# A change to a kernel

A Trainium2 kernel in raw Bass. Each change is traced through the code before it is run; then its result is given, and at the end why.

## The inputs

From the reference program:

~~~python
D_MODEL = 1024
BATCH = 1
SEQ = 1024
DEPTH = 1
RWKV_HEADS = 8
RWKV_HEAD_DIM = 64
RWKV_WIDTH = RWKV_HEADS * RWKV_HEAD_DIM
DECAY_LORA = 64
AAA_LORA = 64
MV_LORA = 32
GATE_LORA = 128
GN_EPS = 64e-5
SG_GROUPS = 8
SG_GROUP_DIM = 64
SG_WIDTH = SG_GROUPS * SG_GROUP_DIM
SG_CHUNK = 128
RWKV_COLS = 3 * RWKV_WIDTH + DECAY_LORA + AAA_LORA + GATE_LORA
SG_COLS = 2 * SG_WIDTH
GATE_COLS = 2 * D_MODEL
IN_COLS = RWKV_COLS + SG_COLS + GATE_COLS
N_EXPERTS = 16
N_EXPERT_GROUPS = 4
EXPERTS_PER_GROUP = N_EXPERTS // N_EXPERT_GROUPS
TOP_K = 2
D_FF_EXPERT = 512
MOE_BLOCK = 128
LN_EPS = 1e-5
DEEPNORM_ALPHA = (2 * DEPTH) ** 0.25
DEEPNORM_BETA = (8 * DEPTH) ** -0.25
kernel_name = 'hybrid_rwkv7_spatialgate_grouped_moe_deepnorm'
_drawn_inputs = setup_inputs
def setup_inputs(seed: int = 0) -> dict:
    key = jax.random.key(seed)
    ks = iter(jax.random.split(key, 40))
    def nrm(shape, scale):
        return jax.random.normal(next(ks), shape, jnp.float32) * scale
    def unif(shape, lo, hi):
        return jax.random.uniform(next(ks), shape, jnp.float32, lo, hi)
    L, D, W, S = DEPTH, D_MODEL, RWKV_WIDTH, SG_WIDTH
    return {
        'x': nrm((BATCH, SEQ, D), 1.0),
        'c': nrm((BATCH, D), 1.0),
        'w_mod': nrm((L, D, 6 * D), 0.5 * D ** -0.5),
        'b_mod': nrm((L, 6 * D), 0.01),
        'w_in': nrm((L, D, IN_COLS), D ** -0.5),
        'rwkv_mu': unif((L, RWKV_COLS), 0.0, 1.0),
        'w0': unif((L, W), -5.0, 0.0),
        'w2': nrm((L, DECAY_LORA, W), 0.5 * DECAY_LORA ** -0.5),
        'a0': nrm((L, W), 0.1),
        'a2': nrm((L, AAA_LORA, W), AAA_LORA ** -0.5),
        'g2': nrm((L, GATE_LORA, W), GATE_LORA ** -0.5),
        'k_k': 0.85 + nrm((L, W), 0.05),
        'k_a': 1.0 + nrm((L, W), 0.05),
        'r_k': nrm((L, RWKV_HEADS, RWKV_HEAD_DIM), 0.1),
        'gn_g': 1.0 + nrm((L, W), 0.05),
        'gn_b': nrm((L, W), 0.01),
        'vm0': nrm((L - 1, W), 0.1),
        'vm1': nrm((L - 1, W, MV_LORA), W ** -0.5),
        'vm2': nrm((L - 1, MV_LORA, W), MV_LORA ** -0.5),
        'sg_ln_g': 1.0 + nrm((L, S), 0.05),
        'sg_ln_b': nrm((L, S), 0.01),
        'w_s': nrm((L, SG_GROUPS, SG_CHUNK, SG_CHUNK), SG_CHUNK ** -0.5),
        'b_s': 1.0 + nrm((L, SG_GROUPS, SG_CHUNK), 0.05),
        'w_branch_a': nrm((L, W, D), W ** -0.5),
        'w_branch_b': nrm((L, S, D), S ** -0.5),
        'w_out': nrm((L, D, D), DEEPNORM_BETA * D ** -0.5),
        'ln1_g': 1.0 + nrm((L, D), 0.05),
        'ln1_b': nrm((L, D), 0.01),
        'router_w': nrm((D, N_EXPERTS), D ** -0.5),
        'router_b': nrm((N_EXPERTS,), 0.01),
        'e_gate': nrm((L, N_EXPERTS, D, D_FF_EXPERT), D ** -0.5),
        'e_up': nrm((L, N_EXPERTS, D, D_FF_EXPERT), D ** -0.5),
        'e_down': nrm((L, N_EXPERTS, D_FF_EXPERT, D), DEEPNORM_BETA * D_FF_EXPERT ** -0.5),
        'ln2_g': 1.0 + nrm((L, D), 0.05),
        'ln2_b': nrm((L, D), 0.01),
    }
def setup_inputs(seed=0):
    import zlib
    import numpy as np
    out = dict(_drawn_inputs(seed))
    spreads = {}
    factors = {'a0': 2.75,
     'gn_b': 4.354,
     'sg_ln_g': 2.706,
     'sg_ln_b': 14.574,
     'ln2_b': 5.709,
     'gn_g': 3.354}
    for name, (base, spread) in spreads.items():
        noise = np.random.default_rng([zlib.crc32(name.encode()), seed]).standard_normal(out[name].shape)
        drawn = base * np.exp(spread * noise) if base else spread * noise
        out[name] = __import__('jax').numpy.asarray(drawn.astype(out[name].dtype))
    for name, factor in factors.items():
        out[name] = (out[name] * factor).astype(out[name].dtype)
    return out
~~~

## The kernel

This version passes the check below. Parts that the changes do not touch are left out, as marked.

~~~python
from contextlib import ExitStack
import numpy as np
import concourse.bass as bass
from concourse import mybir
F32 = mybir.dt.float32
F32R = mybir.dt.float32r
I32 = mybir.dt.int32
U32 = mybir.dt.uint32
ALU = mybir.AluOpType
ACT = mybir.ActivationFunctionType
AX = mybir.AxisListType
ds = bass.ds
P = 128
D = 1024
T = 1024
KC = D // P
NT = T // P
W = 512
NP = W // P
C = 64
NC = T // C
E = 16
# ... lines 23 to 27 left out
ALPHA = 2.0 ** 0.25
# ... lines 29 to 44 left out
Z_V, Z_U, Z_GATE = 14, 18, 22
# ... lines 46 to 72 left out
def build(nc, a, out):
# ... lines 74 to 78 left out
    n2_d = nc.dram_tensor("n2_scratch", (T, D), F32, kind="Internal").ap()
    slot_d = nc.dram_tensor("slot_scratch", ((NB + 2) * P, 1), I32, kind="Internal").ap()
    ys_d = nc.dram_tensor("ys_scratch", ((NB + 1) * P, D), F32, kind="Internal").ap()
    with ExitStack() as top:
        sems = {}
        def sem(name):
            if name not in sems:
                sems[name] = nc.alloc_semaphore(name=name)
            return sems[name]
        def phase_ends(keep=()):
            nc.clear_and_free_semaphores([x for n, x in sems.items() if n not in keep])
            for n in [n for n in sems if n not in keep]:
                del sems[n]
            nc.all_engine_barrier()
        def tiles(stack):
            def sb(name, shape, dt=F32):
                return stack.enter_context(nc.sbuf_tensor(name, shape, dt))
            return sb
        sb = tiles(top)
        ps = top.enter_context(nc.psum_tensor("ps", [P, 8, 512], F32))
# ... lines 99 to 105 left out
        def row(name):
            s, n = ROWS[name]
            return a["rows"][s:s + n].partition_broadcast(P)
        def bank(b, n=512):
            return ps[:, b, 0:n]
        def banks(b):
            return ps[:, b:b + 2, :].rearrange("p a n -> p (a n)")
        with ExitStack() as mixer:
            msb = tiles(mixer)
            gate1b = msb("gate1b", [P, D])
# ... lines 116 to 144 stand in the diff
            with ExitStack() as e:
                env["weights"] = expert_weights(tiles(e), env)
                with ExitStack() as s:
                    route(tiles(s), env, logits, dest, wts, bounds, slot_d)
                    phase_ends(keep=[n for n in sems if n.startswith("e_w")])
                with ExitStack() as s:
                    run_experts(tiles(s), env, bounds, slot_d, n2_d, ys_d, gate2_d)
                    phase_ends()
            with ExitStack() as s:
                combine(tiles(s), env, rt, x1_d, dest, wts, ys_d, out)
                phase_ends()
def project_and_gate(sb, env, yb_d, gate2_d):
    nc, a, ps, k, col, row, bank, banks, sem = (env[n] for n in ("nc", "a", "ps", "k", "col", "row", "bank", "banks", "sem"))
    modc, hT, ring, gate1b = env["modc"], env["hT"], env["ring"], env["gate1b"]
    rt, at, bt, kt, vt = (env[n] for n in ("rt", "at", "bt", "kt", "vt"))
# ... lines 160 to 166 stand in the diff
    cond = sb("cond", [P, KC])
    mod_w = sb("mod_w", [P, 3, 2 * D])
# ... lines 169 to 175 left out
    consts_in, x_in, x_norm, x_turned = sem("consts_in"), [sem("x_in0"), sem("x_in1")], sem("x_norm"), sem("x_turned")
    x_stats, x_rstd, h_evac, h_ready = sem("x_stats"), sem("x_rstd"), sem("h_evac"), sem("h_ready")
    w_in_slot = [sem(f"w_slot{i}") for i in range(4)]
    mod_slot = [sem(f"mod_slot{i}") for i in range(3)]
    cond_ready, mod_acc, mod_mm, mod_ready = sem("cond_ready"), sem("mod_acc"), sem("mod_mm"), sem("mod_ready")
    v_mm, v_gelu, v_var, v_rstd, v_norm, v_scaled = (sem(n) for n in ("v_mm", "v_gelu", "v_var", "v_rstd", "v_norm", "v_scaled"))
    u_mm, u_gelu, s_mm, s_read, yb_ready = (sem(n) for n in ("u_mm", "u_gelu", "s_mm", "s_read", "yb_ready"))
    yb_out, dve_chain, pool_chain, gate2_out = [sem("yb_out0"), sem("yb_out1")], sem("dve_chain0"), sem("pool_chain0"), sem("gate2_out")
    rows_in = sem("rows_in")
# ... lines 185 to 187 left out
    with nc.Block() as block:
        @block.sync
        def _(sp):
# ... lines 191 to 193 left out
            def load_mod(n):
                if n >= 3:
                    sp.wait_ge(mod_acc, n - 2)
                j, kc = divmod(n, KC)
                sp.dma_start(mod_w[:, n % 3, :], a["w_mod"][kc * P:(kc + 1) * P, j * 2 * D:(j + 1) * 2 * D]).then_inc(mod_slot[n % 3], 16)
            for n in range(KC):
                load_mod(n)
            for n, g in enumerate((Z_V, Z_V + 2, Z_U, Z_U + 2)):
# ... lines 202 to 207 stand in the diff
        @block.scalar
        def _(act):
            for i in range(NT):
                if i >= 2:
                    act.wait_ge(x_norm, i - 1)
                act.dma_start(xs[:, i % 2, :], a["x"][i * P:(i + 1) * P, :]).then_inc(x_in[i % 2], 16)
                if i == 0:
                    act.dma_start(gateb, row("gate1")).then_inc(rows_in, 16)
                    act.dma_start(gate2b, row("gate2")).then_inc(rows_in, 16)
# ... lines 217 to 225 left out
                if i >= 1:
                    act.wait_ge(x_turned, i)
                    act.copy(hT[:, :, (i - 1) * P:i * P], banks(2 * ((i - 1) % 2)).rearrange("p (k t) -> p k t", k=KC)).then_inc(h_evac, 1)
            act.wait_ge(x_turned, NT)
            act.copy(hT[:, :, (NT - 1) * P:], banks(2 * ((NT - 1) % 2)).rearrange("p (k t) -> p k t", k=KC)).then_inc(h_evac, 1)
            act.wait_ge(mod_ready, 1)
            act.wait_ge(h_evac, NT)
            for kc in range(1, KC, 2):
                act.activation(hT[:, kc, :], hT[:, kc, :], ACT.Identity, bias=modc[:, 0, kc:kc + 1], scale=modc[:, 1, kc:kc + 1]).then_inc(h_ready, 1)
            for i in range(NT):
# ... lines 236 to 246 stand in the diff
            for p in range(NP):
                act.wait_ge(yb_ready, p + 1)
                act.dma_start(yb_d[p], yb[:, p % 2, :]).then_inc(yb_out[p % 2], 16)
            act.wait_ge(mod_ready, 2)
            act.dma_start(gate2_d, gate2b).then_inc(gate2_out, 16)
        @block.vector
        def _(dve):
# ... lines 254 to 258 left out
            def mod_row(n):
                j, kc = divmod(n, KC)
                dve.wait_ge(mod_slot[n % 3], 16 * (n // 3 + 1))
                if kc == 0:
                    dve.tensor_scalar(macc[j], mod_w[:, n % 3, :], cond[:, kc:kc + 1], None, ALU.mult).then_inc(mod_acc, 1)
                else:
                    dve.wait_ge(mod_acc, n)
                    dve.scalar_tensor_tensor(out=macc[j], in0=mod_w[:, n % 3, :], scalar=cond[:, kc:kc + 1], in1=macc[j],
                                             op0=ALU.mult, op1=ALU.add).then_inc(mod_acc, 1)
            def mod_column(i, name, plus, src):
                return dve.scalar_tensor_tensor(out=modc[:, i, :], in0=src, scalar=plus,
                                                in1=env["cols"][:, COLS[name][0]:COLS[name][0] + KC], op0=ALU.add, op1=ALU.add)
# ... lines 271 to 284 left out
            dve.wait_ge(mod_mm, 1)
            mod_column(0, "shift1", 0.0, ps[:, 4, 0:KC])
            mod_column(1, "scale1", 1.0, ps[:, 4, KC:2 * KC]).then_inc(mod_ready, 1)
            dve.wait_ge(mod_ready, 1)
            dve.wait_ge(h_evac, NT)
            for kc in range(0, KC, 2):
                dve.tensor_scalar(hT[:, kc, :], hT[:, kc, :], modc[:, 1, kc:kc + 1], modc[:, 0, kc:kc + 1], ALU.mult, ALU.add).then_inc(h_ready, 1)
            for i in range(NT):
# ... lines 293 to 296 left out
                mod_row(KC + i)
# ... lines 298 to 303 left out
            for i in range(NT):
# ... lines 305 to 310 stand in the diff
                    dve.wait_ge(yb_out[p % 2], 16)
                dve.wait_ge(rows_in, 112)
                dve.tensor_tensor(yb[:, p % 2, :].rearrange("p (n t) -> p n t", t=P), banks(4 + 2 * (p % 2)).rearrange("p (n t) -> p n t", t=P),
# ... lines 314 to 326 stand in the diff
            pool.wait_ge(consts_in, 48)
# ... lines 328 to 334 left out
        def _(pe):
# ... lines 336 to 344 left out
            def mod_columns(j, at_, b, c0):
                for c in range(KC):
                    ins = pe.matmul(ps[:, b, c0 + c:c0 + c + 1], macc[j][:, at_ + c * P:at_ + (c + 1) * P], k["ones"][:, 0:1], start=True, stop=True)
                return ins
            def mod_row(j, at_, b):
                for h in range(2):
                    ins = pe.matmul(bank(b + h), k["ones"], macc[j][:, at_ + h * 512:at_ + (h + 1) * 512], start=True, stop=True)
                return ins
            pe.wait_ge(mod_acc, KC)
            mod_columns(0, 0, 4, 0)
            mod_columns(0, D, 4, KC).then_inc(mod_mm, 1)
# ... lines 356 to 359 left out
            for i in range(NT):
                if i >= 4:
                    pe.wait_ge(v_gelu, i - 3)
                for half in range(2):
                    for kc in range(KC):
                        ins = pe.matmul(ps[:, i % 4, half * 256:half * 256 + 256], hT[:, kc, i * P:(i + 1) * P], z_w[half][:, :, kc, :],
                                        start=(kc == 0), stop=(kc == KC - 1))
                ins.then_inc(v_mm, 1)
            def mix(p):
                pe.wait_ge(v_scaled, NT)
# ... lines 370 to 377 stand in the diff
                        ins = pe.matmul(ps[64 * h:64 * h + 64, 4 + 2 * (p % 2) + i // 4, (i % 4) * P:(i % 4 + 1) * P],
                                        vg[:, i, 64 * g:64 * g + 64], wst[:, g, :], start=True, stop=True)
                ins.then_inc(s_mm, 1)
            for p in range(NP):
                n = 2 + p // 2
                weights_here(pe, n)
                for h in range(2):
                    m = 2 * p + h
                    pe.wait_ge(v_gelu, NT)
                    if m >= 4:
                        pe.wait_ge(u_gelu, m - 3)
# ... lines 389 to 403 stand in the diff
    reset = sb("reset", [P, T])
    zraw = sb("zraw", [P, 2, T + 1])
    dz = sb("dz", [P, T])
    wa = sb("wa", [P, T])
# ... lines 408 to 419 left out
    S = {n: sem(n) for n in names}
    w_slot = [sem(f"p_w_slot{i}") for i in range(3)]
    g_out, b_out = sem("p_g_out"), sem("p_b_out")
    NZ = 14
    dst_of = [None, None] + [t for p in range(NP) for t in ((rt, p), (kt, p), (vt, p))]
    with nc.Block() as block:
        @block.sync
        def _(sp):
            sp.dma_start(reset[:], a["chunk_start"]).then_inc(S["p_reset_in"], 16)
# ... lines 429 to 435 stand in the diff
            for p in range(NP):
# ... lines 437 to 592 left out
def run_recurrence(sb, env, gates_d, ys_d):
    nc, a, ps, k, col, row, bank, banks, sem = (env[n] for n in ("nc", "a", "ps", "k", "col", "row", "bank", "banks", "sem"))
    hT, ring, rt, at, bt, kt, vt, pc = (env[n] for n in ("hT", "ring", "rt", "at", "bt", "kt", "vt", "pc"))
# ... lines 596 to 601 left out
    S = {n: sem("c_" + n) for n in names}
    gw = [sem("c_gw0"), sem("c_gw1")]
# ... lines 604 to 622 left out
    def chunk(t, c, h):
        return t[64 * h:64 * h + 64, :, ds(c * C, C)]
    def decay(c, h):
        return pc[64 * h:64 * h + 64, :, ds(c, 1)].to_broadcast([64, NP, C])
    with nc.Block() as block:
        @block.sync
        def _(sp):
# ... lines 630 to 642 stand in the diff
            with sp.Fori(0, NI - 1) as i:
                for q in range(2):
# ... lines 645 to 650 left out
            sp.wait_ge(zeros_out, 16)
        @block.gpsimd
# ... lines 653 to 662 stand in the diff
                for h in range(2):
                    ins = pool.tensor_copy(diag(m["abd"], h), chunk(at, c, h))
                ins.then_inc(S["abd"], 1)
                pool.wait_ge(S["abd"], c + 2)
                pool.wait_ge(S["v_tr"], c + 1)
                for h in range(2):
# ... lines 669 to 675 stand in the diff
                ins.then_inc(S["bhbd"], 1)
                pool.wait_ge(S["bhbd"], c + 2)
                pool.wait_ge(S["xraw"], c + 2)
                pool.wait_ge(S["Z_mm"], 3 * c + 1)
# ... lines 680 to 686 stand in the diff
            with pool.Fori(0, NC) as c:
                body(c)
# ... lines 689 to 702 stand in the diff
                    ins.then_inc(S[n], 1)
                def evac(b, ready, value, dst, done):
                    act.wait_ge(S[ready], value + 1)
                    act.copy(dst[:], quads(b)).then_inc(S[done], 1)
# ... lines 707 to 724 left out
                        sigmoid(c, 0)
                act.wait_ge(S["r4_mm"], c + 2)
# ... lines 727 to 733 stand in the diff
                ins.then_inc(S["yout"], 1)
            with act.Fori(0, NC) as c:
                body(c)
# ... lines 737 to 743 stand in the diff
                    ins = dve.tensor_copy(diag(m["bbd"], h), chunk(bt, c, h))
                ins.then_inc(S["bbd"], 1)
                dve.wait_ge(S["kh_tr"], c + 1)
                for h in range(2):
                    ins = dve.tensor_tensor(diag(m["khbd"], h), chunk(kt, c, h), decay(c, h), ALU.mult)
                ins.then_inc(S["khbd"], 1)
                def masked(b, ready, dst, name, done):
                    dve.wait_ge(S[ready], c + 2)
                    dve.tensor_tensor(dst[:], quads(b), mask(name), ALU.mult).then_inc(S[done], 1)
# ... lines 753 to 756 left out
                dve.tensor_tensor(m["R"][:], m["Y"][:], mask("ident"), ALU.add).then_inc(S["R1"], 1)
# ... lines 758 to 767 left out
                dve.tensor_tensor(m["R"][:], m["R"][:], quads(5), ALU.add).then_inc(S["R2"], 1)
                dve.wait_ge(S["r4_mm"], c + 2)
                dve.wait_ge(S["R2"], c + 2)
                dve.tensor_tensor(m["R"][:], m["R"][:], quads(0), ALU.add).then_inc(S["R4"], 1)
# ... lines 772 to 777 left out
                    dve.tensor_tensor(m["R"][:], m["R"][:], quads(3), ALU.add).then_inc(S["R"], 1)
# ... lines 779 to 782 left out
                dve.tensor_tensor(m["S"][:], SPC[:], quads(0), ALU.add).then_inc(S["S"], 1)
            with dve.Fori(0, NC) as c:
                body(c)
# ... lines 786 to 792 stand in the diff
                    for n, (x, y) in enumerate(pairs):
# ... lines 794 to 798 left out
                ins.then_inc(S[done], 1)
            def body(c, q):
                def gate_products():
                    pe.wait_ge(gw[q], 16 * turns[0])
                    for h in range(2):
# ... lines 804 to 810 stand in the diff
                work = gate_products()
# ... lines 812 to 863 left out
                each(4, [("S", "rbd"), (U, "RB"), ("V", "RK")], "y_mm")
                fill(16)
            turns = [None]
            with pe.Fori(0, NI) as i:
# ... lines 868 to 879 stand in the diff
    tmp = sb("tmp", [P, T])
    eps = sb("eps", [P, 1])
    norm_after = {0: 0, 1: 1, 3: 2, 5: 3}
    names = ("w_b w_a yb_in gg_in0 gg_in1 bo_in0 bo_in1 mean_mm var_mm yc sq sd gn ya pb_mm pa_mm mb ma chain pchain "
             "gin0 gin1 eps").split()
    S = {n: sem("x_" + n) for n in names}
    wo_hi = yb[:].rearrange("p q (a n) -> p (q a) n", a=2)
    wo_in = {n: sem("o_" + n) for n in ("o_in", "o2_in")}
# ... lines 888 to 894 stand in the diff
                    sp.wait_ge(S["mb"], min(n - 1, KC))
# ... lines 896 to 904 stand in the diff
        @block.scalar
        def _(act):
            act.wait_ge(S["eps"], 1)
            for p in range(NP):
                if p >= 2:
                    act.wait_ge(S["ya"], p - 1)
                act.dma_start(gg[:, p % 2, :], g_d[p]).then_inc(S[f"gg_in{p % 2}"], 16)
                act.dma_start(bo[:, p % 2, :], bonus_d[p]).then_inc(S[f"bo_in{p % 2}"], 16)
                if p >= 1:
                    act.wait_ge(S["var_mm"], p)
                    act.activation(sq[:, (p - 1) % 2, :], banks(2), ACT.Sqrt, bias=eps[:]).then_inc(S["sd"], 1)
            act.wait_ge(S["var_mm"], NP)
            act.activation(sq[:, (NP - 1) % 2, :], banks(2), ACT.Sqrt, bias=eps[:]).then_inc(S["sd"], 1)
        @block.gpsimd
        def _(pool):
            def square(p):
                pool.wait_ge(S["yc"], p + 1)
                if p >= 2:
                    pool.wait_ge(S["gn"], p - 1)
                pool.tensor_tensor(sq[:, p % 2, :], yc[:, p % 2, :], yc[:, p % 2, :], ALU.mult).then_inc(S["sq"], 1)
# ... lines 925 to 936 left out
        def _(dve):
# ... lines 938 to 950 left out
                dve.tensor_tensor(yc[:, p % 2, :], rt[:, p, :], banks(0), ALU.subtract).then_inc(S["yc"], 1)
# ... lines 952 to 964 left out
            for j in range(KC):
                dve.wait_ge(S["pa_mm"], j + 1)
                dve.wait_ge(S[f"gin{j % 2}"], 16 * ((KC + j) // 2 + 1))
                dve.tensor_tensor(tmp[:], banks(4 + 2 * (j % 2)), gs[:, j % 2, :], ALU.mult).then_inc(S["ma"], 1)
                dve.wait_ge(S["ma"], j + 1)
                dve.wait_ge(S["mb"], KC)
                link(dve.tensor_tensor(mixed[:, j, :], mixed[:, j, :], tmp[:], ALU.add))
        @block.tensor
        def _(pe):
            def heads(b, src, done):
# ... lines 975 to 984 stand in the diff
            pe.wait_ge(S["yb_in"], 16)
# ... lines 986 to 992 stand in the diff
                    if p:
                        pe.wait_ge(S["sd"], p)
                    heads(2, sq[:, p % 2, :], "var_mm")
                    if p + 1 < NP:
                        pe.wait_ge(S["yc"], p + 1)
                        heads(0, rt[:, p + 1, :], "mean_mm")
            pe.wait_ge(S["w_a"], 16)
            pe.wait_ge(S["ya"], NP)
            for j in range(KC):
                if j < 2:
# ... lines 1003 to 1014 stand in the diff
    names = "x_in rows_in rw_in o_in o2_in o_mm stat sd x1r x1s x1 stat2 sd2 n2 n2_out n2_tr h2 r_mm chain res o_read x1_out".split()
    Q = {n: sem("o_" + n) for n in names}
    with nc.Block() as block:
        @block.sync
        def _(sp):
            sp.dma_start(rows[:, 0, :], row("ln1_g")).then_inc(Q["rows_in"], 16)
            sp.dma_start(rows[:, 1, :], row("ln1_b")).then_inc(Q["rows_in"], 16)
            sp.dma_start(rw[:], a["router_w"].rearrange("(k p) n -> p k n", p=P)).then_inc(Q["rw_in"], 16)
# ... lines 1023 to 1037 stand in the diff
        @block.scalar
        def _(act):
            for i in range(NT):
                act.wait_ge(Q["stat"], i + 1)
                act.activation(mv[:, 0, 1:2], mv[:, 0, 1:2], ACT.Sqrt).then_inc(Q["sd"], 1)
                act.wait_ge(Q["stat2"], i + 1)
                act.activation(mv[:, 1, 1:2], mv[:, 1, 1:2], ACT.Sqrt).then_inc(Q["sd2"], 1)
# ... lines 1045 to 1050 left out
                ins.then_inc(Q["h2"], 1)
        @block.gpsimd
        def _(pool):
            pool.wait_ge(Q["rows_in"], 32)
            for i in range(NT):
                pool.wait_ge(Q["x1r"], i + 1)
                pool.tensor_tensor(x1[i], x1[i], rows[:, 0, :], ALU.mult).then_inc(Q["x1s"], 1)
                pool.wait_ge(Q["x1s"], i + 1)
                pool.tensor_tensor(x1[i], x1[i], rows[:, 1, :], ALU.add).then_inc(Q["x1"], 1)
        @block.vector
        def _(dve):
# ... lines 1062 to 1066 left out
            def norm(src, dst, w, stat, sd, i, done):
                for h in range(2):
                    ins = dve.bn_stats(st[:, 2 * w + h, :], src[:, h * 512:(h + 1) * 512])
                link(ins)
                link(dve.bn_aggr(mv[:, w, :], st[:, 2 * w:2 * w + 2, :].rearrange("p a b -> p (a b)")))
                dve.tensor_scalar(mv[:, w, 1:2], mv[:, w, 1:2], LN_EPS, None, ALU.add).then_inc(Q[stat], 1)
                dve.wait_ge(Q[sd], i + 1)
                link(dve.reciprocal(mv[:, w, 1:2], mv[:, w, 1:2]))
                return dve.tensor_scalar(dst, src, mv[:, w, 0:1], mv[:, w, 1:2], ALU.subtract, ALU.mult).then_inc(Q[done], 1)
            for i in range(NT):
                dve.wait_ge(Q["o_mm"], i + 1)
# ... lines 1078 to 1091 stand in the diff
        def _(pe):
            pe.wait_ge(Q["o_in"], 16)
# ... lines 1094 to 1101 left out
            def turn(i):
                pe.wait_ge(Q["n2"], i + 1)
                if i:
                    pe.wait_ge(Q["h2"], i)
# ... lines 1106 to 1125 left out
    full = [env["sem"](f"e_w{n}") for n in "gud"]
# ... lines 1127 to 1130 left out
def route(sb, env, logits, dest, wts, bounds, slot_d):
    nc, a, ps, k, row, sem, small = (env[n] for n in ("nc", "a", "ps", "k", "row", "sem", "small"))
# ... lines 1133 to 1139 left out
    first = sb("r_first", [P, E])
# ... lines 1141 to 1147 left out
    S = {n: sem("r_" + n) for n in names}
# ... lines 1149 to 1248 left out
def run_experts(sb, env, bounds, slot_d, n2_d, ys_d, gate2_d):
    nc, a, ps, k, bank, banks, sem, modc = (env[n] for n in ("nc", "a", "ps", "k", "bank", "banks", "sem", "modc"))
# ... lines 1251 to 1254 left out
    FIRST, LAST = range(2)
    gate2b = env["gate1b"]
# ... lines 1257 to 1267 left out
    S = {n: sem("e_" + n) for names in signals.values() for n in names.split()}
# ... lines 1269 to 1283 left out
    def over_blocks(eng, steps):
        def expert(e, following):
            first, last = bound(eng, e, FIRST), bound(eng, e, LAST)
# ... lines 1287 to 1296 left out
    with nc.Block() as block:
# ... lines 1298 to 1320 left out
        def _(act):
# ... lines 1322 to 1330 left out
            def split(e, n, used):
                act.wait_ge(full[n], 16 * (e + 1))
                need(act, **{("g_mm", "gu_mm", "d_mm")[n]: used})
                for h in range(2):
                    act.copy(half(hi[n], h), half(raw[n], h)).then_inc(S[HI[n]], 1)
# ... lines 1336 to 1355 left out
        def _(dve):
            start_above_zero(dve, "vector")
            def split(e, n):
                for h in range(2):
                    dve.wait_ge(S[HI[n]], 2 * e + h + 2)
                    dve.tensor_tensor(half(lo[n], h), half(raw[n], h), half(hi[n], h).bitcast(F32), ALU.subtract).then_inc(S[LO[n]], 1)
# ... lines 1362 to 1386 left out
        def _(pe):
# ... lines 1388 to 1403 left out
            def steps(b, e, _):
                need(pe, x_hi=b + 1, hid=b)
                for n, done in ((GATE, "g_mm"), (UP, "gu_mm")):
                    w = [lambda kc, t=t: t[:, kc, :] for t in (hi[n], lo[n])]
                    split_product(bank(n), (x_hi, x_lo), w, KC, n, e, lambda: need(pe, x_lo=b + 1)).then_inc(S[done], 1)
                turn(b + 1, b + 1)
                need(pe, hid=b + 1, h_hi=b, h_lo=b)
                for kc in range(FC):
                    ins = pe.transpose(ps[:, 4, kc * P:(kc + 1) * P], hid[:, kc * P:(kc + 1) * P], k["ident"])
                ins.then_inc(S["ht_mm"], 1)
                need(pe, h_hi=b + 1, y=b)
                for h in range(2):
                    w = [lambda kc, t=t: t[:, kc, h * 512:(h + 1) * 512] for t in (hi[DOWN], lo[DOWN])]
                    ins = split_product(bank(6 + h), (h_hi, h_lo), w, FC, DOWN, e, lambda: need(pe, h_lo=b + 1))
                ins.then_inc(S["d_mm"], 1)
            turn(0, 0)
# ... lines 1420 to 1426 stand in the diff
    x1b = sb("x1_back", [P, NT // 2, D])
    x1 = [rt[:, i, :] if i < NT // 2 else x1b[:, i - NT // 2, :] for i in range(NT)]
    rows = sb("rows3", [P, 2, D])
    st = sb("st3", [P, R, 2, 6])
    mv = sb("mv3", [P, R, 3])
    names = "rows_in x1_in first stat sd chain shift n s1 fin".split()
    S = {n: sem("f_" + n) for n in names}
    fetched, stored = ([sem(f"f_{n}{i}") for i in range(R)] for n in ("fetched", "stored"))
    with nc.Block() as block:
        @block.sync
# ... lines 1437 to 1442 stand in the diff
                sp.dma_start(out[i * P:(i + 1) * P, :], f[:, i % R, :]).then_inc(stored[i % R], 16)
# ... lines 1444 to 1446 left out
        def _(pool):
# ... lines 1448 to 1457 left out
            for i in range(NT):
# ... lines 1459 to 1461 left out
                pool.tensor_tensor(f[:, i % R, :], f[:, i % R, :], rows[:, 1, :], ALU.add).then_inc(S["fin"], 1)
# ... lines 1463 to 1544 left out
~~~

## The check

Each version is built for the chip and then run in the instruction-level simulator with its race detector on. The run must end, and the outputs must be finite and agree with the reference within bounds. A version can fail by a data race, a semaphore race, a deadlock, NaN or inf, wrong values, a read of memory that it has not written, or a refusal by the build. The simulator fills memory that was never written with NaN and refuses most reads of bytes that still belong to an earlier tile. The race detector takes semaphore waits and drains, with what follows from them, as order. Queue order serves between TensorE's matmuls and transposes, except in the row-tile case below; on another engine it does not order a compute instruction's write after an earlier compute instruction's read, whatever the distance. It also counts as data races, when nothing orders them, two engines on one PSUM bank and 32-partition quadrant, reads included; two matmuls from different row tiles of one tiling mode into one bank and quadrant; and two Pool instructions in which different Q7 cores both read or both write the same 16 partitions, the cores being counted from each operand's start partition. A wait on an engine's compute instruction covers its earlier compute instructions. Most reads of SBUF or PSUM bytes last written under another tensor's name are refused, padding included.

## Change 1, to the kernel above

~~~diff
--- before.py
+++ after.py
@@ -116,29 +116,31 @@
             env = dict(nc=nc, a=a, ps=ps, k=k, cols=cols, col=col, row=row, bank=bank, banks=banks, sem=sem,
                        modc=modc, small=small, consts=consts, gate1b=gate1b, tiles=tiles, phase_ends=phase_ends)
             gate2_d = nc.dram_tensor("gate2_scratch", (P, D), F32, kind="Internal").ap()
+            rt = msb("rt", [P, NP, T])
+            logits = msb("logits", [P, NT, E])
+            through = mixer.enter_context(ExitStack())
+            ring = tiles(through)("ring", [P, 3, 2, KC, P])
             with ExitStack() as early:
                 esb = tiles(early)
-                rt = msb("rt", [P, NP, T])
                 at, bt, kt, vt = (esb(n, [P, NP, T]) for n in ("at", "bt", "kt", "vt"))
                 pc = esb("pc", [P, NP, NC])
                 hT = esb("hT", [P, KC, T])
-                ring = esb("ring", [P, 3, 2, KC, P])
                 env.update(hT=hT, ring=ring, rt=rt, at=at, bt=bt, kt=kt, vt=vt, pc=pc)
                 with ExitStack() as s:
                     project_and_gate(tiles(s), env, yb_d, gate2_d)
-                    phase_ends()
+                    phase_ends(keep=["p_w_slot0", "p_w_slot1"])
                 with ExitStack() as s:
                     prepare_recurrence(tiles(s), env, g_d, bonus_d)
                     phase_ends()
                 with ExitStack() as s:
                     run_recurrence(tiles(s), env, gates_d, ys_d)
-                    phase_ends()
-            logits = msb("logits", [P, NT, E])
+                    phase_ends(keep=["x_w_b"])
             with ExitStack() as s:
                 x1b = tiles(s)("x1b", [P, NT // 2, D])
                 x1 = [rt[:, i, :] if i < NT // 2 else x1b[:, i - NT // 2, :] for i in range(NT)]
                 mix_branches(tiles(s), env, x1, x1_d, logits, g_d, bonus_d, yb_d, gates_d, n2_d)
                 phase_ends()
+            through.close()
             dest = msb("dest", [P, 2, NT], I32)
             wts = msb("wts", [P, 2, NT])
             bounds = msb("bounds", [1, 2 * E], I32)
@@ -160,7 +162,7 @@
     xs, xn = kt[:, 0:2, :], kt[:, 2:4, :]
     gateb, gate2b = vt[:, 0, :], vt[:, 1, :]
     vg = rt[:].rearrange("p q (a n) -> p (q a) n", n=W)
-    u, yb = at[:, 0:2, :], bt[:, 0:2, :]
+    u, yb = at, bt[:, 0:2, :]
     macc = [x.rearrange("p a t -> p (a t)") for x in (at[:, 2:4, :], kt[:, 0:2, :], bt[:, 2:4, :])]
     stats = sb("stats", [P, NT, 2, 6])
     mv = sb("mv", [P, NT, 2])
@@ -202,6 +204,9 @@
                 sp.dma_start(z_w[n].rearrange("p c k n -> p c (k n)"), a["w_in"][g:g + 2].rearrange("c p n -> p c n")).then_inc(w_in_slot[n], 16)
             for n in range(KC, 3 * KC):
                 load_mod(n)
+            sp.wait_ge(v_mm, NT)
+            for n in range(2):
+                sp.dma_start(ring[:, n].rearrange("p c k n -> p c (k n)"), a["w_in"][2 * n:2 * n + 2].rearrange("c p n -> p c n")).then_inc(sem(f"p_w_slot{n}"), 16)
             for i in range(2):
                 sp.wait_ge(yb_out[i], 32)
             sp.wait_ge(gate2_out, 16)
@@ -236,11 +241,11 @@
                 act.wait_ge(v_mm, i + 1)
                 act.activation(vg[:, i, :], bank(i % 4), ACT.Gelu_apprx_tanh).then_inc(v_gelu, 1)
             for p in range(NP):
-                if p >= 2:
-                    act.wait_ge(yb_ready, p - 1)
+                if p == 2:
+                    act.wait_ge(mod_mm, 1)
                 for h in range(2):
                     act.wait_ge(u_mm, 2 * p + h + 1)
-                    act.activation(u[:, p % 2, h * 512:(h + 1) * 512], bank((2 * p + h) % 4), ACT.Gelu_apprx_tanh).then_inc(u_gelu, 1)
+                    act.activation(u[:, p, h * 512:(h + 1) * 512], bank((2 * p + h) % 4), ACT.Gelu_apprx_tanh).then_inc(u_gelu, 1)
                 if p == 0:
                     act.wait_ge(v_var, 1)
                     act.activation(vmv[:, :, 1:2], vmv[:, :, 1:2], ACT.Sqrt).then_inc(v_rstd, 1)
@@ -305,6 +310,12 @@
                 dve.tensor_scalar(vg[:, i, :], vg[:, i, :], vmv[:, i, 0:1], vmv[:, i, 1:2], ALU.subtract, ALU.mult).then_inc(v_norm, 1)
             for n in range(2 * KC, 3 * KC):
                 mod_row(n)
+            dve.wait_ge(mod_mm, 2)
+            dve.scalar_tensor_tensor(out=gate1b[:], in0=banks(0), scalar=1.0, in1=gateb, op0=ALU.add, op1=ALU.add)
+            dve.scalar_tensor_tensor(out=gate2b, in0=banks(2), scalar=1.0, in1=gate2b, op0=ALU.add, op1=ALU.add)
+            mod_column(2, "shift2", 0.0, ps[:, 7, 0:KC])
+            mod_column(3, "scale2", 1.0, ps[:, 7, KC:2 * KC]).then_inc(mod_ready, 1)
+            dve.wait_ge(mod_ready, 2)
             for p in range(NP):
                 dve.wait_ge(s_mm, p + 1)
                 if p >= 2:
@@ -314,13 +325,7 @@
                                   bsb[:, p, :].unsqueeze(1).to_broadcast([P, NT, P]), ALU.add).then_inc(s_read, 1)
                 dve.wait_ge(s_read, p + 1)
                 dve.wait_ge(u_gelu, 2 * p + 2)
-                dve.tensor_tensor(yb[:, p % 2, :], yb[:, p % 2, :], u[:, p % 2, :], ALU.mult).then_inc(yb_ready, 1)
-            dve.wait_ge(mod_mm, 2)
-            dve.scalar_tensor_tensor(out=gate1b[:], in0=banks(4), scalar=1.0, in1=gateb, op0=ALU.add, op1=ALU.add)
-            dve.scalar_tensor_tensor(out=gate2b, in0=banks(0), scalar=1.0, in1=gate2b, op0=ALU.add, op1=ALU.add)
-            mod_column(2, "shift2", 0.0, ps[:, 6, 0:KC])
-            mod_column(3, "scale2", 1.0, ps[:, 6, KC:2 * KC]).then_inc(mod_ready, 1)
-            dve.wait_ge(mod_ready, 2)
+                dve.tensor_tensor(yb[:, p % 2, :], yb[:, p % 2, :], u[:, p, :], ALU.mult).then_inc(yb_ready, 1)
         @block.gpsimd
         def _(pool):
             pool.wait_ge(rows_in, 112)
@@ -370,8 +375,8 @@
                 pe.wait_ge(rows_in, 112)
                 if p >= 2:
                     pe.wait_ge(s_read, p - 1)
-                if p < 2:
-                    pe.wait_ge(mod_ready, 1)
+                if p == 1:
+                    pe.wait_ge(mod_ready, 2)
                 for i in range(NT):
                     for h in range(2):
                         g = 2 * p + h
@@ -389,15 +394,14 @@
                     for kc in range(KC):
                         ins = pe.matmul(bank(m % 4), z_w[n][:, p % 2, kc, :], hT[:, kc, h * 512:(h + 1) * 512], start=(kc == 0), stop=(kc == KC - 1))
                     ins.then_inc(u_mm, 1)
+            pe.wait_ge(mod_acc, 3 * KC)
+            pe.wait_ge(u_gelu, 2 * NP)
+            mod_row(1, 0, 0)
+            mod_row(2, D, 2)
+            mod_columns(1, D, 7, 0)
+            mod_columns(2, 0, 7, KC).then_inc(mod_mm, 1)
             for p in range(NP):
                 mix(p)
-            pe.wait_ge(mod_acc, 3 * KC)
-            pe.wait_ge(s_read, NP)
-            pe.wait_ge(u_gelu, 2 * NP)
-            mod_row(1, 0, 4)
-            mod_row(2, D, 0)
-            mod_columns(1, D, 6, 0)
-            mod_columns(2, 0, 6, KC).then_inc(mod_mm, 1)
 def prepare_recurrence(sb, env, g_d, bonus_d):
     nc, a, ps, k, col, row, bank, banks, sem = (env[n] for n in ("nc", "a", "ps", "k", "col", "row", "bank", "banks", "sem"))
     hT, ring, rt, at, bt, kt, vt, pc = (env[n] for n in ("hT", "ring", "rt", "at", "bt", "kt", "vt", "pc"))
@@ -429,7 +433,7 @@
             sp.dma_start(lora[0:64, :], a["w2"]).then_inc(S["p_lora_in"], 16)
             sp.dma_start(lora[64:128, :], a["a2"]).then_inc(S["p_lora_in"], 16)
             sp.dma_start(g2[:], a["g2"]).then_inc(S["p_lora_in"], 16)
-            for n in range(NZ // 2):
+            for n in range(2, NZ // 2):
                 if n >= 3:
                     sp.wait_ge(S["p_z_mm"], 4 * (n - 2))
                 sp.dma_start(ring[:, n % 3].rearrange("p c k n -> p c (k n)"), a["w_in"][2 * n:2 * n + 2].rearrange("c p n -> p c n")).then_inc(w_slot[n % 3], 16)
@@ -630,13 +634,14 @@
             for h in range(2):
                 sp.sem_inc(g_out[h], 16)
             def load(c, q):
-                sp.dma_start(ring[:, q, 0].rearrange("p k n -> p (k n)"), a["w_in"][ds(c + Z_GATE, 1)].rearrange("c p n -> p (c n)")).then_inc(gw[q], 16)
+                sp.dma_start(ring[:, 0, q].rearrange("p k n -> p (k n)"), a["w_in"][ds(c + Z_GATE, 1)].rearrange("c p n -> p (c n)")).then_inc(gw[q], 16)
             def store(c):
                 for h in range(2):
                     sp.wait_ge(S["gate_sig"], 2 * c + h + 2)
                     sp.dma_start(gates_d[ds(c, 1), :, h * 512:(h + 1) * 512].rearrange("c p n -> p (c n)"), gst[:, h, :]).then_inc(g_out[h], 16)
             load(0, 0)
             load(1, 1)
+            sp.dma_start(branch_b_weights(ring), a["w_branch_b"].rearrange("(k p) n -> p k n", p=P)).then_inc(sem("x_w_b"), 16)
             sp.wait_ge(nought_ready, 1)
             sp.dma_start(ys_d[E * P:, :].rearrange("(p b) (n c) -> p (b n) c", p=P, c=P),
                          nought[:].unsqueeze(1).to_broadcast([P, (NB + 1 - E) * KC, P])).then_inc(zeros_out, 16)
@@ -653,10 +658,10 @@
         def _(pool):
             start_at_one(pool, "gpsimd")
             pool.memset(nought[:], 0.0).then_inc(nought_ready, 1)
-            for n in "abd bbd kbd rbd vbd bhbd khbd S".split():
+            for n in "abd vbd bhbd".split():
                 ins = pool.memset(m[n][:], 0.0)
             ins.then_inc(S["init"], 1)
-            pool.wait_ge(S["init"], 1)
+            pool.wait_ge(S["init"], 2)
             def body(c):
                 pool.wait_ge(S["u0_mm"], c + 1)
                 pool.wait_ge(S["SPC"], c + 1)
@@ -669,7 +674,7 @@
                     ins = pool.tensor_copy(diag(m["vbd"], h), chunk(vt, c, h))
                 ins.then_inc(S["vbd"], 1)
                 pool.wait_ge(S["vbd"], c + 2)
-                pool.wait_ge(S["init"], 1)
+                pool.wait_ge(S["init"], 2)
                 pool.wait_ge(S["bh_tr"], c + 1)
                 for h in range(2):
                     ins = pool.tensor_tensor(diag(m["bhbd"], h), chunk(bt, c, h), decay(c, h), ALU.mult)
@@ -680,7 +685,7 @@
                 for n in ("o8", "o16", "o32"):
                     ins = pool.tensor_tensor(m[n][:], xraw[:], mask(n), ALU.mult)
                 ins.then_inc(S["offs"], 1)
-                pool.wait_ge(S["init"], 1)
+                pool.wait_ge(S["init"], 2)
                 pool.wait_ge(S["S"], c + 1)
                 pool.wait_ge(S["R2"], c + 2)
                 pool.tensor_tensor(SPC[:], m["S"][:], pc[:, :, ds(c, 1)].to_broadcast([P, NP, P]), ALU.mult).then_inc(S["SPC"], 1)
@@ -689,14 +694,14 @@
         @block.scalar
         def _(act):
             start_at_one(act, "scalar")
-            act.wait_ge(S["init"], 1)
+            act.wait_ge(S["init"], 2)
             def sigmoid(c, h):
                 act.wait_ge(S["gate_mm"], 2 * c + h + 2)
                 act.wait_ge(g_out[h], 16 * c + 16)
                 act.activation(gst[:, h, :], bank(6 + h), ACT.Sigmoid).then_inc(S["gate_sig"], 1)
             def body(c):
                 for n, src, last, at_ in (("kbd", kt, "rk_mm", c), ("rbd", rt, "y_mm", c)):
-                    act.wait_ge(S["init"], 1)
+                    act.wait_ge(S["init"], 2)
                     act.wait_ge(S[last], at_ + 1)
                     for h in range(2):
                         ins = act.copy(diag(m[n], h), chunk(src, c, h))
@@ -727,7 +732,7 @@
                 evac(4, "u0_mm", c + 1, U0, "U0")
                 evac(5, "u_mm", c + 1, U, "U")
                 sigmoid(c, 1)
-                act.wait_ge(S["init"], 1)
+                act.wait_ge(S["init"], 2)
                 act.wait_ge(S["y_mm"], c + 2)
                 for h in range(2):
                     ins = act.copy(chunk(rt, c, h), quads(4)[64 * h:64 * h + 64, :, 64 * h:64 * h + 64])
@@ -737,7 +742,10 @@
         @block.vector
         def _(dve):
             start_at_one(dve, "vector")
-            dve.wait_ge(S["init"], 1)
+            for n in "bbd kbd rbd khbd S".split():
+                ins = dve.memset(m[n][:], 0.0)
+            ins.then_inc(S["init"], 1)
+            dve.wait_ge(S["init"], 2)
             def body(c):
                 dve.wait_ge(S["rb_mm"], c + 1)
                 for h in range(2):
@@ -786,7 +794,7 @@
         @block.tensor
         def _(pe):
             start_at_one(pe, "tensor")
-            pe.wait_ge(S["init"], 1)
+            pe.wait_ge(S["init"], 2)
             def each(b, pairs, done, transpose=False):
                 for p in range(NP):
                     dst = ps[:, b, p * P:(p + 1) * P]
@@ -804,7 +812,7 @@
                         for kc in range(KC):
                             if kc == 0:
                                 pe.wait_ge(S["gate_sig"], 2 * c + 1)
-                            ins = pe.matmul(bank(6 + h), ring[:, q, 0, kc, :], hT[:, kc, h * 512:(h + 1) * 512], start=(kc == 0), stop=(kc == KC - 1))
+                            ins = pe.matmul(bank(6 + h), ring[:, 0, q, kc, :], hT[:, kc, h * 512:(h + 1) * 512], start=(kc == 0), stop=(kc == KC - 1))
                             if kc == KC - 1:
                                 ins.then_inc(S["gate_mm"], 1)
                             yield
@@ -868,12 +876,14 @@
                 turns[0] = i + 1
                 for q in range(2):
                     body(2 * i + q, q)
+def branch_b_weights(ring):
+    return ring[:, 1:3].rearrange("p s c k n -> p (s c k n)").rearrange("p (k n) -> p k n", n=D)
 def mix_branches(sb, env, x1, x1_d, logits, g_d, bonus_d, yb_d, gates_d, n2_d):
     nc, a, ps, k, col, row, bank, banks, sem = (env[n] for n in ("nc", "a", "ps", "k", "col", "row", "bank", "banks", "sem"))
     rt, modc, gate1b = env["rt"], env["modc"], env["gate1b"]
     yb = sb("yb2", [P, NP, T])
     mixed = sb("mixed", [P, KC, T])
-    wab = sb("wab", [P, NP, D])
+    wa, wb = sb("wa_branch", [P, NP, D]), branch_b_weights(env["ring"])
     wob = sb("wob", [P, KC, D // 2])
     gs = sb("gs", [P, 2, T])
     gg, bo, yc, sq = (sb(n, [P, 2, T]) for n in ("gg", "bo", "yc", "sq"))
@@ -888,7 +898,6 @@
     with nc.Block() as block:
         @block.sync
         def _(sp):
-            sp.dma_start(wab[:], a["w_branch_b"].rearrange("(k p) n -> p k n", p=P)).then_inc(S["w_b"], 16)
             sp.dma_start(yb[:], yb_d.rearrange("q p t -> p q t")).then_inc(S["yb_in"], 16)
             for n in range(2 * KC):
                 if n >= 2:
@@ -896,9 +905,10 @@
                 if n >= KC + 2:
                     sp.wait_ge(S["ma"], n - 1 - KC)
                 sp.dma_start(gs[:, n % 2, :], gates_d[n]).then_inc(S[f"gin{n % 2}"], 16)
+                if n == 1:
+                    sp.dma_start(wa[:], a["w_branch_a"].rearrange("(k p) n -> p k n", p=P)).then_inc(S["w_a"], 16)
                 if n == KC - 1:
                     sp.wait_ge(S["pb_mm"], KC)
-                    sp.dma_start(wab[:], a["w_branch_a"].rearrange("(k p) n -> p k n", p=P)).then_inc(S["w_a"], 16)
                     w = a["w_out"].rearrange("(k p) n -> p k n", p=P)
                     sp.dma_start(wob[:], w[:, :, 0:512]).then_inc(wo_in["o_in"], 16)
                     sp.dma_start(wo_hi, w[:, :, 512:1024]).then_inc(wo_in["o2_in"], 16)
@@ -975,10 +985,10 @@
                 for h in range(2):
                     ins = pe.matmul(bank(b + h), k["headmean"], src[:, h * 512:(h + 1) * 512], start=True, stop=True)
                 ins.then_inc(S[done], 1)
-            def project(j, src, done):
+            def project(j, w, src, done):
                 for h in range(2):
                     for q in range(NP):
-                        ins = pe.matmul(bank(4 + 2 * (j % 2) + h), wab[:, q, j * P:(j + 1) * P], src[:, q, h * 512:(h + 1) * 512], start=(q == 0), stop=(q == NP - 1))
+                        ins = pe.matmul(bank(4 + 2 * (j % 2) + h), w[:, q, j * P:(j + 1) * P], src[:, q, h * 512:(h + 1) * 512], start=(q == 0), stop=(q == NP - 1))
                 ins.then_inc(S[done], 1)
             heads(0, rt[:, 0, :], "mean_mm")
             pe.wait_ge(S["w_b"], 16)
@@ -986,7 +996,7 @@
             for j in range(KC):
                 if j >= 2:
                     pe.wait_ge(S["mb"], j - 1)
-                project(j, yb, "pb_mm")
+                project(j, wb, yb, "pb_mm")
                 if j in norm_after:
                     p = norm_after[j]
                     pe.wait_ge(S["sq"], p + 1)
@@ -1003,12 +1013,10 @@
                     pe.wait_ge(S["mb"], KC)
                 else:
                     pe.wait_ge(S["ma"], j - 1)
-                project(j, rt, "pa_mm")
+                project(j, wa, rt, "pa_mm")
     env["phase_ends"](keep=("o_o_in", "o_o2_in"))
-    rows = sb("rows", [P, 2, D])
-    xs = sb("xs2", [P, D])
-    n2 = sb("n2", [P, D])
-    h2 = sb("h2", [P, KC, P])
+    rows, xs, n2 = gg, bo[:, 0, :], bo[:, 1, :]
+    h2 = yc[:, 0, :].rearrange("p (k n) -> p k n", n=P)
     rw = sb("rw", [P, KC, E])
     st = sb("st", [P, 4, 6])
     mv = sb("mv2", [P, 2, 2])
@@ -1023,15 +1031,15 @@
             for i in range(NT):
                 if i:
                     sp.wait_ge(Q["res"], i)
-                sp.dma_start(xs[:], a["x"][i * P:(i + 1) * P, :]).then_inc(Q["x_in"], 16)
+                sp.dma_start(xs, a["x"][i * P:(i + 1) * P, :]).then_inc(Q["x_in"], 16)
                 if i:
                     sp.wait_ge(Q["n2"], i)
-                    sp.dma_start(n2_d[(i - 1) * P:i * P, :], n2[:]).then_inc(Q["n2_out"], 16)
+                    sp.dma_start(n2_d[(i - 1) * P:i * P, :], n2).then_inc(Q["n2_out"], 16)
                 if i > NT // 2:
                     j = i - 1 - NT // 2
                     sp.dma_start(x1_d[j * P:(j + 1) * P, :], x1[i - 1]).then_inc(Q["x1_out"], 16)
             sp.wait_ge(Q["n2"], NT)
-            sp.dma_start(n2_d[(NT - 1) * P:, :], n2[:]).then_inc(Q["n2_out"], 16)
+            sp.dma_start(n2_d[(NT - 1) * P:, :], n2).then_inc(Q["n2_out"], 16)
             sp.dma_start(x1_d[(NT // 2 - 1) * P:, :], x1[NT - 1]).then_inc(Q["x1_out"], 16)
             sp.wait_ge(Q["x1_out"], 16 * (NT // 2))
             sp.wait_ge(Q["n2_out"], 16 * NT)
@@ -1078,14 +1086,14 @@
                 dve.tensor_tensor(tmp[:], banks(2 * (i % 2)), gate1b[:], ALU.mult).then_inc(Q["o_read"], 1)
                 dve.wait_ge(Q["o_read"], i + 1)
                 dve.wait_ge(Q["x_in"], 16 * (i + 1))
-                dve.scalar_tensor_tensor(out=tmp[:], in0=xs[:], scalar=ALPHA, in1=tmp[:], op0=ALU.mult, op1=ALU.add).then_inc(Q["res"], 1)
+                dve.scalar_tensor_tensor(out=tmp[:], in0=xs, scalar=ALPHA, in1=tmp[:], op0=ALU.mult, op1=ALU.add).then_inc(Q["res"], 1)
                 dve.wait_ge(Q["res"], i + 1)
                 norm(tmp[:], x1[i], 0, "stat", "sd", i, "x1r")
                 dve.wait_ge(Q["x1"], i + 1)
                 if i:
                     dve.wait_ge(Q["n2_out"], 16 * i)
                     dve.wait_ge(Q["n2_tr"], i)
-                norm(x1[i], n2[:], 1, "stat2", "sd2", i, "n2")
+                norm(x1[i], n2, 1, "stat2", "sd2", i, "n2")
             dve.wait_ge(Q["r_mm"], NT)
             link(dve.tensor_copy(logits[:].rearrange("p i e -> p (i e)"), bank(6, NT * E)))
         @block.tensor
@@ -1420,7 +1428,7 @@
             over_blocks(pe, steps)
 def combine(sb, env, rt, x1_d, dest, wts, ys_d, out):
     nc, a, row, sem = (env[n] for n in ("nc", "a", "row", "sem"))
-    R = 3
+    R = 5
     ya = [sb(f"ya{i}", [P, D]) for i in range(R)]
     yb = [sb(f"ybb{i}", [P, D]) for i in range(R)]
     f = sb("f", [P, R, D])
@@ -1437,6 +1445,7 @@
         def _(sp):
             sp.dma_start(rows[:, 0, :], row("ln2_g")).then_inc(S["rows_in"], 16)
             sp.dma_start(rows[:, 1, :], row("ln2_b")).then_inc(S["rows_in"], 16)
+            sp.wait_ge(S["first"], 2)
             sp.dma_start(x1b[:], x1_d.rearrange("(i p) n -> p i n", p=P)).then_inc(S["x1_in"], 16)
             for i in range(NT):
                 sp.wait_ge(S["fin"], i + 1)
~~~

### Trace

1. Hunks in diff order.
- build: `rt` and `logits` go to `msb`; `ring` goes to the `through` stack, closed after the mixing phase. `phase_ends` keeps `p_w_slot0/1`, then `x_w_b`.
- project_and_gate: `u` becomes all of `at`. SP preloads ring slots 0 and 1 after `v_mm`. ACT waits `mod_mm` at p == 2. DVE's gate1/gate2/shift2/scale2 block moves ahead of its yb loop and reads banks 0-3 and 7. PE's second modulation block moves ahead of `mix`, whose `mod_ready` wait changes.
- prepare_recurrence: the load loop starts at n = 2.
- run_recurrence: gate weights sit in `ring[:, 0, q]`; branch-b weights load into `ring[:, 1:3]` on `x_w_b`. The memsets are split over Pool and DVE, with `init` waited at 2.
- mix_branches: `wab` splits into `wa` and `wb`; `rows`, `xs`, `n2` and `h2` become views of `gg`, `bo` and `yc`.
- combine: R goes from 3 to 5; a wait on `first` is added.

2. Stack order and space. `through` is entered after `rt` and `logits` and closed once x1b's scope has closed, so release is LIFO. The mixing phase gains ring: 3*2*8*128*4 = 24576 bytes. It loses rows, xs2, n2 and h2: 8192+4096+4096+4096 = 20480. Net growth is 4 KiB there and 512 bytes (`logits`) in the early phases. Combine gains 3*2*4096 = 24 KiB, reaching roughly 110 KiB. The total with constants cannot be formed from the printed lines; nothing suggests a refusal.

3. Ring preload. Does it overwrite live weights? `z_w` is defined in omitted lines. V weights are z_w[0] and z_w[1], last read by the matmul that raises `v_mm` to 8; SP waits `v_mm, NT`. U weights are z_w[2] and z_w[3], whose placement is not printed. In prepare, slots 0 and 1 already carry 16 on kept semaphores; n = 2 fills slot 2, and n = 3 waits `p_z_mm` 4 before refilling slot 0. The counts continue unchanged.

4. `u = at`, with macc[0] = at[:, 2:4]. ACT writes u[:, 2] at p = 2 after `act.wait_ge(mod_mm, 1)`. That increment hangs on PE's last read of macc[0], after PE waited `mod_acc, KC`, so both DVE's writes and PE's reads precede it. PE raises it before any `u_mm`, so no cycle forms. The removed `yb_ready` wait guarded reuse of u[:, p % 2], which no longer happens.

5. PE's moved block. It waits `mod_acc` 24 and `u_gelu` 8. DVE reaches mod_row(23) after v_norm, which needs ACT's sqrt at p == 0, itself after u_mm 2: no cycle. `mod_row(1, 0, 0)` fills banks 0-1 with gate1, `mod_row(2, D, 2)` fills banks 2-3 with gate2, and the columns go to bank 7, columns 0-7 and 8-15. DVE reads `banks(0)`, `banks(2)` and `ps[:, 7, ...]`, which match. The GELU reads of banks 0-3 finished by `u_gelu` 8.

6. The mix waits. p = 0 writes banks 4-5 and lost its `mod_ready, 1` wait; DVE read bank 4 for mod_ready 1. Is this open? `pe.wait_ge(v_scaled, NT)` precedes it. The scaling should follow DVE's `v_norm`, which is behind the bank-4 reads; Pool's loop is omitted, but in-place scaling of vg needs that wait. p = 1 writes banks 6-7 after `mod_ready, 2`, behind DVE's bank-7 reads. Banks p = 2 and 3 have `s_read`.

7. DVE's moved block and its other inputs. The first instruction is `scalar_tensor_tensor(out=gate1b[:], in0=banks(0), ..., in1=gateb)`. `gateb` is vt[:, 0, :] and `gate2b` vt[:, 1, :]. Who writes them? ACT at i == 0: `act.dma_start(gateb, row("gate1")).then_inc(rows_in, 16)`, and the same for gate2. Seven transfers share `rows_in`, so of its counts only 112 proves that both landed; the Trainium skill's DMA page says completion is not FIFO per issuing engine and only the full semaphore count means the data is there.

8. Does DVE hold `rows_in` 112 at that point? The only printed DVE wait is `dve.wait_ge(rows_in, 112)` inside `for p in range(NP)`. Formerly the gate adds stood after that loop, so four such waits preceded them. Now the adds stand before the loop. Just ahead is `dve.wait_ge(mod_mm, 2)`.

9. Does `mod_mm` 2 imply it? PE formerly ran `mix(0..3)` first, each with `pe.wait_ge(rows_in, 112)`. Now the modulation block precedes every mix. Its printed waits are `mod_acc` 24 and `u_gelu` 8. `mod_acc` comes from DVE, gated by `mod_slot` and `cond`. `u_gelu` comes from ACT, which issued the row loads but prints no wait for their completion; its printed waits up to the last GELU are x_norm, x_turned, mod_ready, h_evac, v_mm, u_mm, v_var and mod_mm. Pool does wait `rows_in, 112`, but its result `v_scaled` is awaited by PE only inside mix, later. No printed DVE wait names Pool's result.

10. So both old routes, the direct wait and the one through PE's mix, were removed from before the read. `gate2b` is worse: DVE also writes it in place, so the pending row transfer is unordered against a write too. Elapsed time of v and u work makes the values likely right, yet gives the detector no order. DVE lines 254-258, 271-284, 293-296 and 298-303 are omitted, and PE lines 336-344 and 356-359; a `rows_in` wait there would close this, but none is printed.

11. run_recurrence. Pool zeroes abd, vbd and bhbd; DVE zeroes bbd, kbd, rbd, khbd and S: all eight names. One increment each gives 2, and every printed wait asks 2. Gate products read `ring[:, 0, q]`, 1024 elements each; branch-b occupies slots 1 and 2, 4096 elements = 4*1024. The prepare phase's ring reads end at its barrier. `x_w_b` survives `phase_ends` and is the same `sem("x_w_b")` that PE awaits at 16.

12. mix_branches. `wa` has its own tensor, so its load at n == 1 needs no guard. `wo_hi` over `yb` keeps `pb_mm, KC`. The views gg [P, 2, 1024], bo halves and yc[:, 0] as 8x128 fit in shape, and a barrier separates them from former use. They are read under the same tensor names after fresh writes.

13. combine. `sp.wait_ge(S["first"], 2)` delays x1b. The consumer lines for `first` are omitted; items 0 and 1 use `rt`, so two increments need not depend on x1b. The deadlock question stays with unseen lines and has no printed evidence.

14. Weighing. Ring reuse, banks, init counts and kept semaphores hold. The standing fault is DVE's access to `gateb` and `gate2b` with no order after the DMAs that fill them. The forecast is a data race in project_and_gate, with unseen waits as the main doubt.

Verdict before the run: it fails with a data race (chance of passing: 35 in 100).

### Result

The version passed the check.

## Why change 1 passed

A near version deadlocked:

~~~text
DeadlockException: Deadlock detected!
simulate(): machine quiescent with 44 timeline(s) still parked — deadlock:
  core 0 I-109: parked on SemWait { wait: SyncWait { sync_type: semaphore, id: 131, ant_name: Some("yb_out0"), wait_mode: sem_ge_imm, wait_value: Some(32), wait_reg: None }, receive_overhead_ns: 0 }
  core 0 I-200: parked on SemWait { wait: SyncWait { sync_type: semaphore, id: 130, ant_name: Some("yb_ready"), wait_mode: sem_ge_imm, wait_value: Some(1), wait_reg: None }, receive_overhead_ns: 4 }
[cut]
~~~

From that version to this one:

~~~diff
--- before.py
+++ after.py
@@ -163,5 +163,5 @@
     gateb, gate2b = vt[:, 0, :], vt[:, 1, :]
     vg = rt[:].rearrange("p q (a n) -> p (q a) n", n=W)
-    u, yb = at[:, 0:2, :], bt[:, 0:2, :]
+    u, yb = at, bt[:, 0:2, :]
     macc = [x.rearrange("p a t -> p (a t)") for x in (at[:, 2:4, :], kt[:, 0:2, :], bt[:, 2:4, :])]
     stats = sb("stats", [P, NT, 2, 6])
@@ -242,9 +242,9 @@
                 act.activation(vg[:, i, :], bank(i % 4), ACT.Gelu_apprx_tanh).then_inc(v_gelu, 1)
             for p in range(NP):
-                if p >= 2:
-                    act.wait_ge(yb_ready, p - 1)
+                if p == 2:
+                    act.wait_ge(mod_mm, 1)
                 for h in range(2):
                     act.wait_ge(u_mm, 2 * p + h + 1)
-                    act.activation(u[:, p % 2, h * 512:(h + 1) * 512], bank((2 * p + h) % 4), ACT.Gelu_apprx_tanh).then_inc(u_gelu, 1)
+                    act.activation(u[:, p, h * 512:(h + 1) * 512], bank((2 * p + h) % 4), ACT.Gelu_apprx_tanh).then_inc(u_gelu, 1)
                 if p == 0:
                     act.wait_ge(v_var, 1)
@@ -326,5 +326,5 @@
                 dve.wait_ge(s_read, p + 1)
                 dve.wait_ge(u_gelu, 2 * p + 2)
-                dve.tensor_tensor(yb[:, p % 2, :], yb[:, p % 2, :], u[:, p % 2, :], ALU.mult).then_inc(yb_ready, 1)
+                dve.tensor_tensor(yb[:, p % 2, :], yb[:, p % 2, :], u[:, p, :], ALU.mult).then_inc(yb_ready, 1)
         @block.gpsimd
         def _(pool):
~~~

The place most easily broken is the order ACT, PE, DVE around the moved modulation block. PE now waits `pe.wait_ge(u_gelu, 2 * NP)`, all 8 GELUs, before the `mod_mm` increment to 2. DVE waits `dve.wait_ge(mod_mm, 2)` before any `yb_ready`. ACT's eight GELUs must therefore not depend on `yb_ready`.

The near version kept `act.wait_ge(yb_ready, p - 1)`. At p = 2 that asks for 1 with only 4 GELUs done, so ACT, PE and DVE wait in a ring. The message's I-200, parked on `yb_ready` at 1, is likely this wait; SP's `yb_out0` wait for 32 follows from it.

Here `u = at` gives each p its own slot, so the reuse wait is not needed. Slots 2 and 3 are macc[0], `at[:, 2:4, :]`, and `act.wait_ge(mod_mm, 1)` keeps ACT off them until PE has read it. PE raises that before any `u_mm`, so it closes no ring. The deciding rule is in the code: a wait cannot be met if its increment lies behind the waiter.

The pass means the detector also found the `gateb` and `gate2b` accesses ordered; the printed lines do not show by which wait.

On a chip. No chip run of this version is shown, and a pass in the simulator leaves that open.

The trace in hindsight. Steps 10 and 14 went wrong; steps 7 to 9 reported the printed lines correctly. From the absence of a printed `rows_in` wait before `in1=gateb`, step 10 concluded "no order", and step 14 called it the standing fault. Seven transfers and 112 were counted correctly, but the printed lines left the order undecided, and a missing quotation is not a race. The passing version does not have that race by the checker.

Step 4 rightly closed the overlap of `u` with macc[0]. It treated the dropped `yb_ready` wait only as a reuse guard, and step 5 tested the cycle only through `v_norm`. Neither followed `yb_ready` behind DVE's `mod_mm` 2 and PE's `u_gelu` 8, which shows why that wait had to go.

Step 6 rested bank 4 on unprinted scaling. A printed chain closes it: PE waits `mod_acc` 24 before `mix`, and DVE's `mod_row(KC + i)` comes after `dve.wait_ge(mod_ready, 1)`, which follows its bank-4 reads.

To carry over. When a block that waits for all of a producer's results moves ahead of the consumer loop, follow every wait of that producer on the consumer, and check that the wider buffer which replaces the reuse wait has its other use of those bytes ordered.
